# A change to a kernel

A Trainium2 kernel in raw Bass. Each change is traced through the code before it is run; then its result is given, and at the end why.

## The inputs

From the reference program:

~~~python
D_MODEL = 1024
BATCH = 1
SEQ = 512
DEPTH = 1
DEC_BATCH = 1
DEC_SEQ = 64
PAST_LEN = 512
CHUNK = 64
WINDOW = 128
WIN_CHUNKS = WINDOW // CHUNK
ATTN_HEADS = 8
ATTN_KV_HEADS = 2
ATTN_GROUP = ATTN_HEADS // ATTN_KV_HEADS
ATTN_HEAD_DIM = 64
RET_HEADS = 4
RET_KEY_DIM = 128
RET_VALUE_DIM = 256
RET_ROPE_BASE = 10000.0
FFN_HIDDEN = ((8 * D_MODEL + 3 * 256 - 1) // (3 * 256)) * 256
PLE_DIM = 256
NORM_EPS = 1e-6
GN_EPS = 1e-5
IN_SIZES = (ATTN_HEADS * ATTN_HEAD_DIM, ATTN_KV_HEADS * ATTN_HEAD_DIM, ATTN_KV_HEADS * ATTN_HEAD_DIM,
            RET_HEADS * RET_KEY_DIM, RET_HEADS * RET_KEY_DIM, RET_HEADS * RET_VALUE_DIM,
            RET_HEADS * RET_VALUE_DIM, D_MODEL, D_MODEL)
D_IN = sum(IN_SIZES)
kernel_name = 'swa_sink_retention_hybrid_stream_step'
_drawn_inputs = setup_inputs
def setup_inputs(seed: int = 0) -> dict:
    key = jax.random.key(seed)
    ks = jax.random.split(key, 24)
    f32 = jnp.float32
    n_win = min(WINDOW, PAST_LEN)
    def nrm(k, shape, scale):
        return jax.random.normal(k, shape, f32) * scale
    def gain(k):
        return 1.0 + nrm(k, (DEPTH, D_MODEL), 0.01)
    return {
        'x_prompt': nrm(ks[0], (BATCH, SEQ, D_MODEL), 1.0),
        'x_sample': nrm(ks[1], (DEC_BATCH, DEC_SEQ, D_MODEL), 1.0),
        'p_prompt': nrm(ks[2], (DEPTH, BATCH, SEQ, PLE_DIM), 1.0),
        'p_sample': nrm(ks[3], (DEPTH, DEC_BATCH, DEC_SEQ, PLE_DIM), 1.0),
        'cache_attn_k': nrm(ks[4], (DEPTH, DEC_BATCH, n_win, ATTN_KV_HEADS, ATTN_HEAD_DIM), 1.0),
        'cache_attn_v': nrm(ks[5], (DEPTH, DEC_BATCH, n_win, ATTN_KV_HEADS, ATTN_HEAD_DIM), 1.0),
        'state_ret': nrm(ks[6], (DEPTH, DEC_BATCH, RET_HEADS, RET_KEY_DIM, RET_VALUE_DIM), 0.5),
        'g_mix_pre': gain(ks[7]),
        'w_in': nrm(ks[8], (DEPTH, D_MODEL, D_IN), D_MODEL ** -0.5),
        'attn_sinks': nrm(ks[9], (DEPTH, ATTN_HEADS), 1.0),
        'w_branch_attn': nrm(ks[10], (DEPTH, ATTN_HEADS * ATTN_HEAD_DIM, D_MODEL), (ATTN_HEADS * ATTN_HEAD_DIM) ** -0.5),
        'w_branch_ret': nrm(ks[11], (DEPTH, RET_HEADS * RET_VALUE_DIM, D_MODEL), (RET_HEADS * RET_VALUE_DIM) ** -0.5),
        'w_out': nrm(ks[12], (DEPTH, D_MODEL, D_MODEL), D_MODEL ** -0.5),
        'g_mix_post': gain(ks[13]),
        'g_ffn_pre': gain(ks[14]),
        'w_ffn_gate': nrm(ks[15], (DEPTH, D_MODEL, FFN_HIDDEN), D_MODEL ** -0.5),
        'w_ffn_up': nrm(ks[16], (DEPTH, D_MODEL, FFN_HIDDEN), D_MODEL ** -0.5),
        'w_ffn_down': nrm(ks[17], (DEPTH, FFN_HIDDEN, D_MODEL), FFN_HIDDEN ** -0.5),
        'g_ffn_post': gain(ks[18]),
        'w_ple_proj': nrm(ks[19], (DEPTH, PLE_DIM, D_MODEL), PLE_DIM ** -0.5),
        'w_ple_gate': nrm(ks[20], (DEPTH, D_MODEL, D_MODEL), D_MODEL ** -0.5),
    }
def setup_inputs(seed=0):
    import zlib
    import numpy as np
    out = dict(_drawn_inputs(seed))
    spreads = {}
    factors = {'g_mix_pre': 3.462,
     'attn_sinks': 8.0,
     'g_mix_post': 6.909,
     'g_ffn_pre': 7.156,
     'g_ffn_post': 8.0}
    for name, (base, spread) in spreads.items():
        noise = np.random.default_rng([zlib.crc32(name.encode()), seed]).standard_normal(out[name].shape)
        drawn = base * np.exp(spread * noise) if base else spread * noise
        out[name] = __import__('jax').numpy.asarray(drawn.astype(out[name].dtype))
    for name, factor in factors.items():
        out[name] = (out[name] * factor).astype(out[name].dtype)
    return out
~~~

## The kernel

This version passes the check below. Parts that the changes do not touch are left out, as marked.

~~~python
from contextlib import ExitStack
import numpy as np
import concourse.bass as bass
from concourse import mybir
F32 = mybir.dt.float32
F32R = mybir.dt.float32r
ALU = mybir.AluOpType
ACT = mybir.ActivationFunctionType
P = 128
D = 1024
SEQ, DEC = 512, 64
ROWS = SEQ + DEC
HALF = ROWS // 2
PADROWS = ROWS + 64
RT = PADROWS // P
KD = D // P
HEADS, KV, HD = 8, 2, 64
GROUP = HEADS // KV
KW = 2 * P
RH, RK, RV = 4, 128, 256
EV = RV // P
# ... lines 22 to 44 left out
T_ID = 0
# ... lines 46 to 85 left out
def span(start, size):
    return slice(start, start + size) if isinstance(start, int) else bass.ds(start, size)
def wait(eng, sem, value):
    if not (isinstance(value, int) and value <= 0):
        eng.wait_ge(sem, value)
PLACES = [
    [("att", "A", 0), ("ret", "A", 0)],
    [("att", "N", 0)],
    [("ret", "B", 0), ("ret", "A", 1), ("ret", "N", 0)],
    [("att", "B", 0), ("ret", "C", 0)],
    [("att", "C", 0), ("ret", "B", 1), ("ret", "A", 2), ("ret", "N", 1)],
    [("ret", "C", 1), ("att", "A", 1)],
    [("ret", "B", 2), ("ret", "A", 3), ("ret", "N", 2)],
    [("ret", "C", 2), ("att", "N", 1)],
    [("att", "B", 1), ("ret", "B", 3), ("ret", "A", 4), ("ret", "N", 3)],
    [("ret", "C", 3), ("att", "C", 1)],
    [("ret", "B", 4), ("ret", "N", 4), ("v", None, 0)],
    [("ret", "C", 4), ("v", None, 1)],
]
# ... lines 105 to 110 stand in the diff
    if isinstance(b, int) and b == RH:
        return DEC, 0, P + DEC, {0: P, 1: DEC}
    return P, 0, KW, {0: P, 1: P}
GROUPS = (range(0, 8), range(8, 15), range(15, 22))
PLAIN = 3
QUART = KD // 2 * P
HT, HP = 3, HALF // 3
# ... lines 118 to 122 left out
def group_of(i):
    return next(g for g, tiles in enumerate(GROUPS) if i in tiles)
def down_tiles(n):
    return len(GROUPS[n // KD])
def event_order():
    def both(kind, cs):
# ... lines 129 to 134 left out
    for g, tiles in enumerate(GROUPS):
# ... lines 136 to 142 left out
    for g, tiles in enumerate(GROUPS):
# ... lines 144 to 150 left out
def weight_places():
# ... lines 152 to 154 left out
    for n, u in enumerate(use_order()):
# ... lines 156 to 161 left out
        size = 1 if u[0] == "prod" else 2
# ... lines 163 to 184 left out
RAW, LOADS, RAW_FREED = raw_places()
def bank_turns():
    bank, turn = {}, {}
# ... lines 188 to 201 left out
        bank[e], turn[e] = b, used[b]
# ... lines 203 to 212 left out
S_STEP = {PS1: 0, PS2: 1, PS4: 2, PS3: 3}
def encoder_layer(nc, x_p, x_s, p_p, p_s, cache_k, cache_v, state_in, g_mix_pre, w_in, sinks_in,
                  w_ba, w_br, w_out, g_mix_post, g_ffn_pre, w_fg, w_fu, w_fd, g_ffn_post, w_pp, w_pg,
                  table_in, scratch, y_p, y_s, k_p, v_p, r_p, k_s, v_s, r_s):
    with ExitStack() as ctx:
        base = (nc.sbuf_base + 63) // 64 * 64
        cursor = [base]
        def place(name, shape, dt=F32, at=None):
            size = int(np.prod(shape[1:])) * 4
# ... lines 222 to 230 left out
        ident = tab[:, T_ID:T_ID + P]
# ... lines 232 to 241 left out
        zt = place("zt", [P, 2, ROWS])
# ... lines 243 to 259 left out
        o_ret = place("o_ret", [P, KD, ROWS], at=c_at)
# ... lines 261 to 279 left out
        prob = place("prob", [P, GROUP, KW])
        prob_t = place("prob_t", [P, 2, GROUP * P])
# ... lines 282 to 287 left out
        vr = place("vr", [P, 2, RT, RV])
        gr = place("gr", [P, 2, EV, ROWS])
# ... lines 290 to 293 left out
        o_norm = place("o_norm", [P, 2, RV])
# ... lines 295 to 329 left out
        yt = place("yt", [P, 2, HALF])
        y_row = place("y_row", [P, 4, HT, P])
# ... lines 332 to 348 left out
        kept = place("kept", [P, 4, HALF], at=kept_at)
        up = place("up", [P, ROWS], at=sq_at)
        mb = place("mb", [P, ROWS], at=e_at + slab)
        assert e_at + slab + ROWS * 4 <= split_at
# ... lines 353 to 360 stand in the diff
        x_in = [sem(f"x_in{q}") for q in range(QUARTERS)]
        p_in = sem("p_in")
        cache_in = sem("cache_in")
        loaded = [sem(f"loaded{s}") for s in range(4)]
# ... lines 365 to 380 left out
        v_t, v_rows = sem("v_t"), sem("v_rows")
        sg_ready, g_ready = sem("sg_ready"), sem("g_ready")
        att_staged, cache_staged, att_score, att_top, att_exp, att_den, att_prob, att_t = (
            sem("att_staged"), sem("cache_staged"), sem("att_score"), sem("att_top"), sem("att_exp"), sem("att_den"),
            sem("att_prob"), sem("att_t"))
        att_t0, att_t1, att_pv, att_out = sem("att_t0"), sem("att_t1"), sem("att_pv"), sem("att_out")
        ret_kst, ret_qd, ret_A, ret_sd, ret_kd = (
            sem("ret_kst"), sem("ret_qd"), sem("ret_A"), sem("ret_sd"), sem("ret_kd"))
        ret_B, ret_state, ret_mom, ret_grstd, ret_norm, ret_C, ret_gated = (
            sem("ret_B"), sem("ret_state"), sem("ret_mom"), sem("ret_grstd"), sem("ret_norm"),
            sem("ret_C"), sem("ret_gated"))
        state_in_s, state_p_out, state_s_out = sem("state_in_s"), sem("state_p_out"), sem("state_s_out")
# ... lines 393 to 405 left out
        y_ready, y_t, y_rows = sem("y_ready"), sem("y_t"), sem("y_rows")
# ... lines 407 to 410 left out
        CREDIT = 1
# ... lines 412 to 423 left out
        side = [small[:, 1024 + 512 * h:1536 + 512 * h] for h in range(2)]
# ... lines 425 to 434 left out
        def gate_raw(c):
            if c < 4:
                return raw_of(RAW[("gate", c)])
            s = QUARTER[("gate", c)] // 2
            return (wlo_raw if s < 2 else wlo2_raw)[:, s % 2, :]
        def gate_high(c):
            return gate_hi[c // 2][:, c % 2, :] if c < 4 else hi_of(QUARTER[("gate", c)])
        def gate_low(c):
            if c < 4:
                s = RAW[("gate", c)]
                return (raw_lo if s < 2 else raw2_lo)[:, s % 2, :]
            return lo_of(QUARTER[("gate", c)])
        def t_full(t):
# ... lines 448 to 453 stand in the diff
            def load(vs, parts):
                v, s = vs
                wait(sp, lo_ready, 2 * v + s - 1)
                assert len(parts) == 2
                for dst, src in parts:
                    sp.dma_start(dst, src).then_inc(loaded[s], 16)
            def columns(vs, view, col, k0=0, ks=KD):
                first = (ks + 1) // 2
                s = vs[1]
                slot = raw[:, s, :].rearrange("p (k n) -> p k n", n=P)
                load(vs, [(slot[:, 0:first, :], view[:, k0:k0 + first, span(col, P)]),
                          (slot[:, first:ks, :], view[:, k0 + first:k0 + ks, span(col, P)])])
            def q_columns(vs, j):
                slot = raw[:, vs[1], :].rearrange("p (k n) -> p k n", n=P)
                load(vs, [(slot[:, :, 0:HD], wi[:, :, span(C_QA + HD * j, HD)]),
                          (slot[:, :, HD:P], wi[:, :, span(C_QA + HD * (j + GROUP), HD)])])
# ... lines 470 to 472 left out
            def x_quarter(q):
# ... lines 474 to 476 left out
                sp.dma_start(x_row[0:DEC, RT - 1, cols], x_s[0][:, cols]).then_inc(x_in[q], 16)
# ... lines 478 to 501 left out
            def load_two(u, view, col, k0=0, ks=KD):
# ... lines 503 to 508 left out
                first = (ks + 1) // 2
# ... lines 510 to 548 left out
        def _(pe):
            def products(s, a, ks, rhs_h, rhs_l, first, last, tile_at):
                ins = None
                for n, k in enumerate(ks):
                    at = tile_at(k)
                    for m, (w, x) in enumerate(((whi, rhs_h), (whi, rhs_l), (wlo, rhs_h))):
                        for hf in range(2):
                            ins = nc.tensor.matmul(
# ... lines 557 to 559 left out
            def run_unit(vs, wa, rhs, ks=KD, k0=0, first=True, last=True, ready=None,
# ... lines 561 to 566 left out
                if between is not None:
                    for part in (range(ks // 2), range(ks // 2, ks)):
                        ins = products(s, a, part, lambda k: rh_[:, k, :], lambda k: rl_[:, k, :],
# ... lines 570 to 572 left out
                elif ready is None:
                    ins = products(s, a, range(ks), lambda k: rh_[:, k0 + k, :], lambda k: rl_[:, k0 + k, :],
                                   first, last, lambda k: k * P)
                else:
                    for k in range(ks):
                        ready(k0 + k)
                        ins = products(s, a, [k], lambda k: rh_[:, k0 + k, :], lambda k: rl_[:, k0 + k, :],
                                       first and k == 0, last and k == ks - 1, lambda k: k * P)
                ins.then_inc(unit_done, 1)
            def run_pair(units, jobs, rhs, ready, lag, before=None, tail=None):
                for step in range(KD + lag):
                    for n, k in ((0, step), (1, step - lag)):
# ... lines 585 to 594 left out
                        ins = products(s, a, [k], lambda k: rhs[0][:, k, :], lambda k: rhs[1][:, k, :],
# ... lines 596 to 600 left out
            def row_factor(n):
                pe.wait_ge(rstd_ready, n + 1)
                for r in range(RT):
                    size = P if r < RT - 1 else DEC
                    ins = nc.tensor.matmul(small[:, r * P:r * P + size], rstd[0:size, r:r + 1].to_broadcast([size, P]),
# ... lines 606 to 612 left out
            def x_transposes(k):
# ... lines 614 to 619 left out
                src, col = (x_row, k * P) if k < KD else (p_row, (k - KD) * P)
                for r in range(RT):
                    size = P if r < RT - 1 else DEC
                    ins = nc.tensor.transpose(small[:, at + r * P:at + r * P + size],
                                              src[0:size, r, col:col + P], ident[0:size, 0:size])
                ins.then_inc(xt_psum, 1)
# ... lines 626 to 643 left out
            vt_tmp = prob[:, 0:3, :].rearrange("p j n -> p (j n)")
            for r in range(RT):
                size = P if r < RT - 1 else DEC
                nc.tensor.transpose(att[0:size, r * P:(r + 1) * P], vt_tmp[:, r * P:r * P + size], ident)
            nc.tensor.transpose(small[:, 1024:1152], kt[:, P + SEQ - P:P + SEQ], ident)
            nc.tensor.transpose(small[0:DEC, 1152:1280], kt[:, P + SEQ:P + ROWS], ident)
            nc.tensor.transpose(small[:, 1664:1664 + 4 * KD], g_row[:, :], ident[0:4 * KD, 0:4 * KD])
            nc.tensor.matmul(small[:, 1728:1728 + HEADS], ones[0:1, :], sink_row[0:1, :], start=True, stop=True)
            nc.tensor.transpose(small[:, 1536:1664], ck_row[:, :], ident).then_inc(kv_t, 1)
            for n in (2, 3):
                run_unit(unit(U_Q + n), unit(J_Q + n), (xh, xl))
            def att_piece(piece, p, b):
                n = 2 * b + p
                nq, k0, k1, tiles = block_size(b)
                if piece == "A":
                    if isinstance(b, int) and b == 0 and p == 0:
                        pe.wait_ge(va_rows, 2)
                    pe.wait_ge(att_staged, b + 1)
                    if isinstance(b, int) and b == RH:
                        pe.wait_ge(cache_staged, 1)
                    wait(pe, att_out, n)
                    wait(pe, v_rows, 2 * b)
                    for j in range(2):
                        for g in range(KV):
                            slot = 2 * g + j
                            ins = nc.tensor.matmul(att[0:nq, slot * KW + k0:slot * KW + k1],
                                                   q_st[64 * g:64 * g + 64, 2 * p + j, 0:nq],
                                                   k_st[64 * g:64 * g + 64, k0:k1], start=True, stop=True)
                    ins.then_inc(att_score, 1)
                elif piece == "B":
                    pe.wait_ge(att_prob, n + 1)
# ... lines 675 to 682 stand in the diff
                    pe.wait_ge(att_t1, n + 1)
                    for t, nk in tiles.items():
                        for g in range(KV):
                            ins = nc.tensor.matmul(att[64 * g:64 * g + 64, 0:2 * nq], v_st[0:nk, t, 64 * g:64 * g + 64],
                                                   prob_t[0:nk, t, 2 * g * nq:2 * (g + 1) * nq],
                                                   start=t == min(tiles), stop=t == 1)
                    ins.then_inc(att_pv, 1)
            def ret_piece(piece, c, r, slot):
                n = 5 * r + c
                if piece == "A":
                    pe.wait_ge(ret_sd, n + CREDIT)
                    pe.wait_ge(ret_kd, n + CREDIT)
                    pe.wait_ge(ret_gated, 5 * r + max(0, c - 1) + CREDIT)
                    pe.wait_ge(rotated, 2 * r + 2)
                    pe.wait_ge(ret_kst, n + 1 + CREDIT)
                    nc.tensor.matmul(ret_s, rk_st[:, c % 2, :], qr[:, slot, c * P:(c + 1) * P] if isinstance(slot, int)
                                     else qr[:, bass.ds(slot, 1), c * P:(c + 1) * P].rearrange("p a n -> p (a n)"),
                                     start=True, stop=True)
                    nc.tensor.transpose(ret_kt, rk_st[:, c % 2, :], ident).then_inc(ret_A, 1)
                elif piece == "B":
                    pe.wait_ge(ret_sd, n + 1 + CREDIT)
                    pe.wait_ge(ret_kd, n + 1 + CREDIT)
                    pe.wait_ge(ret_qd, n + 1 + CREDIT)
                    pe.wait_ge(ret_state, n + CREDIT)
                    pe.wait_ge(ret_norm, n + CREDIT)
                    pe.wait_ge(v_rows, 2 * r + 2)
                    v = vr[:, slot, c, :] if isinstance(slot, int) else \
                        vr[:, bass.ds(slot, 1), c, :].rearrange("p a n -> p (a n)")
                    if c == RT - 1:
                        pe.wait_ge(state_in_s, 16 * (r + 1))
                    nc.tensor.matmul(ret_o, s_dec[:, c % 2, :], v, start=True, stop=c == 0)
                    if c > 0:
                        nc.tensor.matmul(ret_o, q_dec[:, c % 2, :], (state_s if c == RT - 1 else state_p)[:, :],
                                         start=False, stop=True)
                    nc.tensor.matmul(ret_dl, k_dec[:, c % 2, :], v, start=True, stop=True).then_inc(ret_B, 1)
                elif piece == "C":
                    pe.wait_ge(ret_norm, n + 1 + CREDIT)
                    pe.wait_ge(ret_gated, n + CREDIT)
# ... lines 721 to 727 stand in the diff
                pe.wait_ge(acc_free[a], w + 1)
# ... lines 729 to 737 stand in the diff
                        att_piece(piece, c, b)
                    elif kind == "ret" and r is not None:
                        ret_piece(piece, c, r, slot)
                    elif kind == "v" and h is not None:
# ... lines 742 to 758 left out
            merge(U_MRG, J_MRG, 4, 0, ready=(lambda k: pe.wait_ge(branch_lo, k + 1),
                                             lambda k: pe.wait_ge(branch_lo, GROUP + k + 1)))
# ... lines 761 to 796 left out
            def half_unit(kind, c, h, x_h, x_l, ks=KD, ready=None, hooks={}):
# ... lines 798 to 800 left out
                for k in range(ks):
                    if ready is not None:
                        ready(k)
                    ins = triple(e, weight((kind, c), k), x_h[:, k, cols(h)], x_l[:, k, cols(h)], k == 0, k == ks - 1)
# ... lines 805 to 808 left out
            def several(kind, jobs, x_h, x_l, ks=KD, ready=None, hooks={}):
                for k in range(ks):
                    if ready is not None:
                        ready(k)
                    for c, h in jobs:
# ... lines 814 to 817 left out
                        ins = triple(e, weight((kind, c), k), x_h[:, k, cols(h)], x_l[:, k, cols(h)], k == 0, k == ks - 1)
# ... lines 819 to 822 left out
            def half_sums_of(h, ready):
                pe.wait_ge(*ready)
                for i in range(HT):
                    at = h * HALF + i * HP
                    ins = nc.tensor.matmul(side[h][0:HP, HALF + i:HALF + i + 1], sqacc[:, at:at + HP], ones[:, 0:1],
                                           start=True, stop=True)
                ins.then_inc(half_sums[h], 1)
            def half_factor(h, n):
                pe.wait_ge(half_rstd[h], n + 1)
                for i in range(HT):
                    ins = nc.tensor.matmul(side[h][:, i * HP:(i + 1) * HP],
# ... lines 834 to 854 left out
            def ple_units(cs):
                for c in cs:
                    for h in range(2):
                        e = ("ple", c, h)
                        open_bank(e)
                        for k in range(KP):
                            at = slice(c * P, (c + 1) * P)
                            ins = triple(e, (whi_p[:, k, at], wlo_p[:, k, at]), ph[:, k, cols(h)], pl[:, k, cols(h)],
# ... lines 863 to 879 left out
            def product(i, t):
# ... lines 881 to 886 left out
                for k in range(KD // 2):
                    ins = triple(e, weight(e, k), x_h[:, k, :], x_l[:, k, :], k == 0, k == KD // 2 - 1)
# ... lines 889 to 891 left out
            for g, tiles in enumerate(GROUPS):
                for i in tiles:
# ... lines 894 to 896 left out
                c0, ks = KD * g, len(tiles)
                several("down", ((c0, 0), (c0, 1)), fh, fl, ks, ready=lambda k: f_wait(tiles[k]))
# ... lines 899 to 902 left out
                half_unit("down", c, 0, fh, fl, ks)
            half_unit("down", c0 + 4, 1, fh, fl, ks, hooks={4: lambda: half_sums_of(0, (sq_added, 24))})
            half_unit("down", c0 + 5, 1, fh, fl, ks, hooks={1: lambda: half_factor(0, 2)})
            half_unit("down", c0 + 6, 1, fh, fl, ks)
            half_unit("down", c0 + 7, 1, fh, fl, ks)
            def y_transposes(n):
# ... lines 909 to 916 stand in the diff
            several("gate", ((2, 0), (3, 0)), yh, yl, hooks={0: lambda: half_factor(1, 2)})
            several("gate", ((0, 1), (1, 1)), yh, yl, ready=lambda k: pe.wait_ge(y_lo, 3 * KD + k + 1),
                    hooks={5: lambda: y_transposes(0)})
            several("gate", ((2, 1), (3, 1)), yh, yl, hooks={1: lambda: y_transposes(1), 3: lambda: y_transposes(2),
                                                             5: lambda: y_transposes(3)})
            half_unit("gate", 4, 0, yh, yl, hooks={1: lambda: y_transposes(4), 4: lambda: y_transposes(5)})
            half_unit("gate", 4, 1, yh, yl, hooks={1: lambda: y_transposes(6), 3: lambda: y_transposes(7),
                                                   5: lambda: y_transposes(8)})
            for c in range(5, KD):
                for h in range(2):
                    half_unit("gate", c, h, yh, yl, hooks={4: lambda: y_transposes(2 * c + h - 1)})
# ... lines 928 to 930 left out
        def _(act):
            def split_hi(vs, n=KD * P):
                v, s = vs
                act.wait_ge(loaded[s], 32 * (v + 1))
                wait(act, unit_done, 2 * v + s - 1)
                nc.scalar.activation(whi[:, s, 0:n], raw[:, s, 0:n], ACT.Copy).then_inc(hi_ready, 1)
            def settled():
                act.sem_inc(act_passed, 1)
            act.dma_start(ident, table_in[:, T_ID:T_ID + P]).then_inc(ident_in, 16)
            act.dma_start(g_row[0:KD, :], g_mix_pre[0].rearrange("(k p) -> k p", p=P)).then_inc(gain_in, 16)
            for s_ in (state_p_out, state_s_out):
                act.sem_inc(s_, 16 * CREDIT)
            def row_squares(r):
                size = P if r < RT - 1 else DEC
                for q in range(QUARTERS):
                    act.wait_ge(x_in[q], 32)
                wait(act, squares_ready, r)
                nc.scalar.activation(square[0:size, :], x_row[0:size, r, :], ACT.Square,
                                     accum_out=rowsum[0:size, r:r + 1]).then_inc(squares_ready, 1)
# ... lines 950 to 961 left out
            def row_factor(n):
                act.wait_ge(bcast_done, n + 1)
                nc.scalar.activation(rb[:, :], small[:, 0:ROWS], ACT.Copy).then_inc(rb_ready, 1)
# ... lines 965 to 967 left out
            for k in range(KP):
                act.wait_ge(xt_copied, KD + k + 1)
                nc.scalar.activation(ph[:, k, :], (ta, tb)[k][:, :], ACT.Copy).then_inc(ph_ready, 1)
# ... lines 971 to 973 left out
            nc.scalar.activation(va[0:DEC, RT, :], att[0:DEC, SEQ:SEQ + P], ACT.Copy).then_inc(va_rows, 1)
            nc.scalar.activation(k_row[:, 0, :], small[:, 1024:1152], ACT.Copy)
            nc.scalar.activation(k_row[0:DEC, 1, :], small[0:DEC, 1152:1280], ACT.Copy).then_inc(kv_rows, 1)
            split_hi(unit(U_HEAD))
            split_hi(unit(U_HEAD + 1))
            def att_piece(piece, p, b):
                n = 2 * b + p
                nq, k0, k1, tiles = block_size(b)
                if piece == "A":
                    act.wait_ge(att_top, n + 1)
                    for j in range(GROUP):
                        nc.scalar.activation(prob[0:nq, j, k0:k1], prob[0:nq, j, k0:k1], ACT.Exp,
# ... lines 986 to 996 stand in the diff
                    settled()
                    nc.scalar.activation(o_att[:, 2 * p:2 * p + 2, span(P * b, nq)], src, ACT.Copy).then_inc(att_out, 1)
            def head_job(t, h):
                w, a = unit(J_HEAD + t, 6, h)
                if t in (0, 2):
                    act.wait_ge(acc_free[a], w + 1)
                    m = 2 * h + t // 2
                    wait(act, rotated, m)
                    wait(act, g_ready, m)
                    nc.scalar.activation(tb[0:64, :], zt[64:128, a, :], ACT.Copy)
                    nc.scalar.activation(tb[64:128, :], zt[0:64, a, :], ACT.Copy).then_inc(swap_ready, 1)
                elif t in (1, 5):
                    act.wait_ge(acc_free[a], w + 1)
                    m = 2 * h + t // 5
                    wait(act, g_ready, m)
                    act.wait_ge(rotated, m + 1)
                    nc.scalar.activation(tb[:, :], zt[:, a, :], ACT.Sigmoid).then_inc(sg_ready, 1)
            def state_piece(piece, c, r):
                if piece == "A" and c == 1:
                    act.wait_ge(state_s_out, 16 * (r + CREDIT))
# ... lines 1017 to 1019 left out
                elif piece == "B" and c >= RT - 2:
                    out, st, done = ((r_p, state_p, state_p_out), (r_s, state_s, state_s_out))[c - (RT - 2)]
                    act.wait_ge(ret_state, 5 * r + c + 1 + CREDIT)
                    settled()
                    act.dma_start(out[0, 0, span(r, 1)].rearrange("a d e -> d (a e)"), st[:, :]).then_inc(done, 16)
# ... lines 1025 to 1039 left out
            def gate(w, a, dst):
# ... lines 1041 to 1048 left out
            def branch_parts(tiles):
                for k in tiles:
                    dst, src = (ah[:, k, :], o_att[:, k, :]) if k < GROUP else \
# ... lines 1052 to 1241 left out
            def product_out(i, t, first, last):
# ... lines 1243 to 1251 left out
                if t == PS3:
                    for p in (PA1, PS4):
                        gate = ("prod", i, p)
# ... lines 1255 to 1275 left out
            def down_square(c, h):
                e = ("down", 2 * KD + c, h)
                act.wait_ge(bank_read[BANK[e]], TURN[e] + 1)
                if c == 0:
                    dst = sqacc[:, cols(h)]
                else:
                    n = SQUARES.index((c, h))
                    act.wait_ge(sq_added, len(SQUARES) + max(n - 1, 0))
                    dst = sq_out[:, n % 2, :]
                nc.scalar.activation(dst, wd[:, c, cols(h)], ACT.Square).then_inc(sq_ready, 1)
# ... lines 1286 to 1308 left out
            def gate_out(n):
                e = Y_ORDER[n]
                act.wait_ge(pe_done, EVENT[e])
                wait(act, y_ready, n - 1)
                nc.scalar.activation(tb[:, cols(n % 2)], bank_of(e), ACT.Sigmoid).then_inc(bank_read[BANK[e]], 1)
                if e[2] == 1 and e[1] < 4:
                    gate_operand(e[1] + 4)
# ... lines 1316 to 1322 stand in the diff
            for n in range(4):
                y_rows_out(n)
                gate_out(n + 4)
            y_rows_out(4)
            y_rows_out(5)
# ... lines 1328 to 1336 left out
        def _(dve):
            def settled():
                dve.sem_inc(dve_passed, 1)
# ... lines 1340 to 1344 left out
            def row_factor(n, src, done):
                dve.wait_ge(done[0], done[1])
                nc.vector.tensor_scalar(rowvar[:, 0:RT], src, 1.0 / D, EPS, ALU.mult, ALU.add).then_inc(var_ready, 1)
# ... lines 1348 to 1352 left out
            nc.vector.tensor_copy(gains[:, 0:KD], small[:, 1536:1536 + KD]).then_inc(gain_ready, 1)
# ... lines 1354 to 1417 left out
            def att_piece(piece, p, b):
                n = 2 * b + p
                nq, k0, k1, tiles = block_size(b)
                if piece == "A":
# ... lines 1422 to 1425 left out
                    for j in range(GROUP):
                        nc.vector.tensor_tensor_reduce(
                            out=prob[0:nq, j, k0:k1], in0=att[0:nq, j * KW + k0:j * KW + k1], in1=mcol, scale=SCALE,
                            scalar=sinks[0:nq, sink_of(p, j):sink_of(p, j) + 1], op0=ALU.add, op1=ALU.max,
                            accum_out=top[0:nq, j:j + 1]).then_inc(dve_top, 1)
                    dve.wait_ge(dve_top, 6 * n + 4)
                    nc.vector.tensor_scalar(neg_top[0:nq, :], top[0:nq, :], -1.0, None, ALU.mult).then_inc(dve_top, 1)
                    dve.wait_ge(dve_top, 6 * n + 5)
                    pair = sinks[0:nq, :].rearrange("p (g j) -> p g j", g=KV)[:, :, 2 * p:2 * p + 2]
                    nc.vector.tensor_tensor(top[0:nq, :].rearrange("p (g j) -> p g j", g=KV), pair,
                                            neg_top[0:nq, :].rearrange("p (g j) -> p g j", g=KV), ALU.add).then_inc(att_top, 1)
                elif piece == "N":
                    dve.wait_ge(att_exp, n + 1)
                    nc.vector.tensor_tensor(den[0:nq, :], den[0:nq, :], sink_exp[0:nq, :], ALU.add).then_inc(dve_top, 1)
                    dve.wait_ge(dve_top, 6 * n + 6)
                    nc.vector.reciprocal(den[0:nq, :], den[0:nq, :]).then_inc(att_den, 1)
                    dve.wait_ge(att_den, n + 1)
                    for j in range(GROUP):
                        ins = nc.vector.tensor_scalar(prob[0:nq, j, k0:k1], prob[0:nq, j, k0:k1], den[0:nq, j:j + 1], None,
                                                      ALU.mult)
# ... lines 1446 to 1452 stand in the diff
                n = 5 * r + c
                at, size = row_tile(c)
                if piece == "A":
                    dve.wait_ge(ret_B, n + 1 + CREDIT - earlier_use(c))
                    q = qr[:, span(slot, 1), c * P:(c + 1) * P].rearrange("p a n -> p (a n)")
                    nc.vector.tensor_tensor(q_dec[:, c % 2, :], q, tab[:, span(T_QD + P * r, P)], ALU.mult).then_inc(ret_qd, 1)
                    dve.wait_ge(ret_A, n + 1 + CREDIT)
                    nc.vector.tensor_tensor(s_dec[:, c % 2, :], ret_s, tab[:, span(T_DEC + P * r, P)], ALU.mult).then_inc(ret_sd, 1)
                    nc.vector.tensor_scalar(k_dec[:, c % 2, :], ret_kt, tab[:, span((T_KDS if c == RT - 1 else T_KD) + r, 1)],
                                            None, ALU.mult).then_inc(ret_kd, 1)
                elif piece == "B":
                    dve.wait_ge(ret_B, n + 1 + CREDIT)
                    if c == 0:
                        dve.wait_ge(state_p_out, 16 * (r + CREDIT))
                        nc.vector.tensor_scalar(state_p[:, :], ret_dl, 1.0, None, ALU.mult).then_inc(ret_state, 1)
                    else:
                        st, gl = (state_s, T_GLS) if c == RT - 1 else (state_p, T_GL)
                        nc.vector.scalar_tensor_tensor(st[:, :], st[:, :], tab[:, span(gl + r, 1)], ret_dl,
                                                       ALU.mult, ALU.add).then_inc(ret_state, 1)
                    nc.vector.bn_stats(stats[:, 0:6], ret_o).then_inc(dve_ret, 1)
# ... lines 1473 to 1477 left out
                elif piece == "N":
                    dve.wait_ge(ret_grstd, n + 1 + CREDIT)
                    dve.wait_ge(ret_C, n + 1 + CREDIT - earlier_use(c))
                    nc.vector.tensor_scalar(o_norm[:, c % 2, :], ret_o, moments[:, 0:1], grstd[:, 0:1],
                                            ALU.subtract, ALU.mult).then_inc(ret_norm, 1)
# ... lines 1483 to 1491 stand in the diff
                if t in (1, 3):
                    wait(dve, g_ready, 2 * h + t // 3)
                scaled_out(zt[:, a, :], w, a, U_HEAD + t + 6 * h)
            def rotate(t, h, slot):
                m = 2 * h + t // 2
                dve.wait_ge(swap_ready, m + 1)
                nc.vector.tensor_tensor(tb[:, :], tb[:, :], rot[:, 1, :], ALU.mult).then_inc(dve_rot, 1)
                dve.wait_ge(dve_rot, m + 1)
                dve.wait_ge(cos_ready, m + 1)
                if not isinstance(h, int):
                    dve.wait_ge(ret_A, 5 * (h - 1) + CREDIT)
                    dve.wait_ge(ret_kst, 5 * (h - 1) + CREDIT)
                dst = (qr if t == 0 else kr)[:, span(slot, 1), 0:ROWS].rearrange("p a n -> p (a n)")
                nc.vector.tensor_tensor(dst, ta[:, :], tb[:, :], ALU.add).then_inc(rotated, 1)
            def v_out(e, h, slot):
# ... lines 1507 to 1516 stand in the diff
                    if kind == "att":
                        att_piece(piece, c, b)
                    elif kind == "ret" and r is not None:
                        ret_piece(piece, c, r, rslot)
# ... lines 1521 to 1533 left out
            def branch_parts(tiles):
                for k in tiles:
                    dst, hi, src = (al[:, k, :], ah[:, k, :], o_att[:, k, :]) if k < GROUP else \
                        (rl[:, k - GROUP, :], rh[:, k - GROUP, :], o_ret[:, k - GROUP, :])
                    dve.wait_ge(branch_hi, k + 1)
                    nc.vector.tensor_tensor(dst, src, hi.bitcast(F32), ALU.subtract).then_inc(branch_lo, 1)
            for t in range(8):
# ... lines 1541 to 1545 left out
                wait(dve, gate_sig[a], t // 2)
# ... lines 1547 to 1552 left out
            def gated(u, j, per, c, n, slot, col):
# ... lines 1554 to 1556 left out
                gate = sig[:, span(slot, 1), n, :].rearrange("p a (h n) -> p (a h) n", h=2)
# ... lines 1558 to 1562 left out
            def merged_lo(c):
                dve.wait_ge(m_hi, c + 1)
                dst = ml[:, span(c, 1), :].rearrange("p a n -> p (a n)")
# ... lines 1566 to 1599 left out
            def lo(u):
                dve.wait_ge(hi_ready, MADE[u])
                q = QUARTER[u]
                dst, high = lo_of(q), hi_of(q).bitcast(F32)
                if u[0] != "prod":
                    n = (down_tiles(u[1]) if u[0] == "down" else KD) * P
                    src = raw_of(RAW[u])
                else:
                    n = QUART
                    if u[2] in (PA0, PA1):
                        src = raw_of(RAW[("prod", u[1], 0)])[:, (0 if u[2] == PA0 else QUART):]
                    elif u[2] == PB1:
                        src = raw_of(RAW[("prod", u[1], 1)])[:, QUART:]
                    else:
                        src = s_sum[:, S_STEP[u[2]], :]
# ... lines 1615 to 2071 left out
~~~

## The check

Each version is built for the chip and then run in the instruction-level simulator with its race detector on. The run must end, and the outputs must be finite and agree with the reference within bounds. A version can fail by a data race, a semaphore race, a deadlock, NaN or inf, wrong values, a read of memory that it has not written, or a refusal by the build. The simulator fills memory that was never written with NaN and refuses most reads of bytes that still belong to an earlier tile.

## Change 1, to the kernel above

~~~diff
--- before.py
+++ after.py
@@ -105,6 +105,7 @@
 BRANCH_TILES = (0, 5, 10, GROUP + KD)
 def earlier_use(c):
     return 1 if c == 0 else 2
+TILE = P // 2
 def block_size(b):
     if isinstance(b, int) and b == 0:
         return P, P, KW, {1: P}
@@ -353,8 +354,9 @@
         acc = ctx.enter_context(nc.psum_tensor("acc", [P, 2, 2, 512], F32))
         small = ctx.enter_context(nc.psum_tensor("small", [P, 2048], F32))
         att = small[:, 0:1024]
-        ret_s, ret_kt, ret_ot = small[:, 1024:1152], small[:, 1152:1280], small[:, 1280:1536]
-        ret_o, ret_dl = small[:, 1536:1792], small[:, 1792:2048]
+        ret_o, ret_s = small[:, 1024:1280], small[:, 1280:1408]
+        ret_dl, ret_kt = small[:, 1536:1792], small[:, 1792:1920]
+        ret_ot = [small[:, 1408 + 512 * u:1536 + 512 * u] for u in range(2)]
         tables_in = sem("tables_in")
         gains_in = sem("gains_in")
         ident_in, gain_in = sem("ident_in"), sem("gain_in")
@@ -448,6 +450,12 @@
             return (t_low_part if t < 2 else t_high_part)[:, t % 2]
         def halves(ap):
             return ap.rearrange("p (h n) -> p h n", h=2)
+        def prob_half(u, tiles):
+            t0 = min(tiles)
+            return prob_t[:, t0:, :].rearrange("p t (j n) -> p (t j) n", n=P)[:, :, TILE * u:TILE * (u + 1)]
+        def att_half(u, tiles):
+            at = GROUP * min(tiles) * TILE
+            return att[:, 512 * u + at:512 * (u + 1)].rearrange("p (j n) -> p j n", n=TILE)
         block = ctx.enter_context(nc.Block())
         @block.sync
         def _(sp):
@@ -675,8 +683,14 @@
                     pe.wait_ge(att_top, n + 1)
                     for t, nk in tiles.items():
                         for j in range(GROUP):
-                            ins = nc.tensor.transpose(att[0:nk, t * 512 + j * nq:t * 512 + (j + 1) * nq],
-                                                      prob[0:nq, j, t * P:t * P + nk], ident[0:nq, 0:nq])
+                            if nq < P:
+                                ins = nc.tensor.transpose(att[0:nk, t * 512 + j * nq:t * 512 + (j + 1) * nq],
+                                                          prob[0:nq, j, t * P:t * P + nk], ident[0:nq, 0:nq])
+                                continue
+                            for u in range(2):
+                                at, rows = 512 * u + (GROUP * t + j) * TILE, slice(TILE * u, TILE * (u + 1))
+                                ins = nc.tensor.transpose(att[:, at:at + TILE], prob[rows, j, t * P:(t + 1) * P],
+                                                          ident[rows, rows])
                     ins.then_inc(att_t, 1)
                 elif piece == "C":
                     pe.wait_ge(att_t0, n + 1)
@@ -721,7 +735,10 @@
                     pe.wait_ge(ret_sd, 5 * r + min(c + 2, RT) + CREDIT)
                     pe.wait_ge(ret_kd, 5 * r + min(c + 2, RT) + CREDIT)
                     for e in range(EV):
-                        ins = nc.tensor.transpose(ret_ot[:, e * P:(e + 1) * P], o_norm[:, c % 2, e * P:(e + 1) * P], ident)
+                        for u in range(1 if c == RT - 1 else 2):
+                            rows = slice(TILE * u, TILE * (u + 1))
+                            ins = nc.tensor.transpose(ret_ot[u][:, e * TILE:(e + 1) * TILE],
+                                                      o_norm[rows, c % 2, e * P:(e + 1) * P], ident[rows, rows])
                     ins.then_inc(ret_C, 1)
             def v_transposes(e, h):
                 w, a = unit(J_HEAD + (3, 4)[e], 6, h)
@@ -729,9 +746,13 @@
                 wait(pe, v_rows, 2 * h + e)
                 pe.wait_ge(att_t1, 2 * h + 2)
                 pe.wait_ge(att_out, 2 * h + 2)
-                for r in range(RT - 1):
-                    nc.tensor.transpose(att[:, r * P:(r + 1) * P], zt[:, a, r * P:(r + 1) * P], ident)
-                nc.tensor.transpose(att[0:DEC, SEQ:SEQ + P], zt[:, a, SEQ:ROWS], ident).then_inc(v_t, 1)
+                for r in range(RT):
+                    size = P if r < RT - 1 else DEC
+                    for u in range(2):
+                        at, cells = 512 * u + r * TILE, slice(TILE * u, TILE * (u + 1))
+                        ins = nc.tensor.transpose(att[0:size, at:at + TILE], zt[cells, a, r * P:r * P + size],
+                                                  ident[cells, cells])
+                ins.then_inc(v_t, 1)
             def pieces(place, h, b, r, slot):
                 for kind, piece, c in PLACES[place]:
                     if kind == "att":
@@ -909,8 +930,10 @@
                 pe.wait_ge(y_ready, n + 1)
                 wait(pe, y_rows, n - 1)
                 for i in range(HT):
-                    ins = nc.tensor.transpose(side[n % 2][0:HP, i * P:(i + 1) * P],
-                                              yt[:, n % 2, i * HP:(i + 1) * HP], ident)
+                    for u in range(2):
+                        at, cells = 256 * (n % 2) + i * TILE, slice(TILE * u, TILE * (u + 1))
+                        ins = nc.tensor.transpose(side[u][0:HP, at:at + TILE], yt[cells, n % 2, i * HP:(i + 1) * HP],
+                                                  ident[cells, cells])
                 ins.then_inc(y_t, 1)
             several("gate", ((0, 0), (1, 0)), yh, yl, ready=lambda k: pe.wait_ge(y_lo, 2 * KD + k + 1),
                     hooks={5: lambda: half_sums_of(1, (sq_added, 28))})
@@ -986,11 +1009,12 @@
                                              bias=neg_top[0:nq, j:j + 1], accum_out=den[0:nq, j:j + 1])
                     nc.scalar.activation(sink_exp[0:nq, :], top[0:nq, :], ACT.Exp).then_inc(att_exp, 1)
                 elif piece == "B":
-                    if 0 in tiles:
-                        act.wait_ge(att_t, n + 1)
-                        nc.scalar.activation(prob_t[:, 0, 0:GROUP * nq], att[:, 0:GROUP * nq], ACT.Copy).then_inc(att_t0, 1)
+                    act.wait_ge(att_t, n + 1)
+                    if nq < P:
+                        dst, src = prob_t[:, 0, 0:GROUP * nq], att[:, 0:GROUP * nq]
                     else:
-                        act.sem_inc(att_t0, 1)
+                        dst, src = prob_half(0, tiles), att_half(0, tiles)
+                    nc.scalar.activation(dst, src, ACT.Copy).then_inc(att_t0, 1)
                 elif piece == "C":
                     act.wait_ge(att_pv, n + 1)
                     src = att[:, 0:2 * nq].rearrange("p (j n) -> p j n", j=2)
@@ -1316,7 +1340,8 @@
             def y_rows_out(n):
                 act.wait_ge(y_t, n + 1)
                 wait(act, y_out[n % 4], Y_BEFORE[n])
-                nc.scalar.activation(y_row[0:HP, n % 4, :, :].rearrange("p i n -> p (i n)"), side[n % 2][0:HP, 0:HT * P],
+                both = small[0:HP, 1024:2048].rearrange("p (u q i n) -> p q i u n", u=2, q=2, n=TILE)
+                nc.scalar.activation(y_row[0:HP, n % 4, :, :].rearrange("p i (u n) -> p i u n", u=2), both[:, n % 2, 0:HT],
                                      ACT.Copy).then_inc(y_rows, 1)
             for n in range(4):
                 gate_out(n)
@@ -1446,7 +1471,11 @@
                     ins.then_inc(att_prob, 1)
                 elif piece == "B":
                     dve.wait_ge(att_t, n + 1)
-                    nc.vector.tensor_copy(prob_t[0:tiles[1], 1, 0:GROUP * nq], att[0:tiles[1], 512:512 + GROUP * nq]).then_inc(att_t1, 1)
+                    if nq < P:
+                        dst, src = prob_t[0:tiles[1], 1, 0:GROUP * nq], att[0:tiles[1], 512:512 + GROUP * nq]
+                    else:
+                        dst, src = prob_half(1, tiles), att_half(1, tiles)
+                    nc.vector.tensor_copy(dst, src).then_inc(att_t1, 1)
             def row_tile(c):
                 return (c * P, P if c < RT - 1 else DEC)
             def ret_piece(piece, c, r, slot):
@@ -1483,9 +1512,9 @@
                 elif piece == "C":
                     dve.wait_ge(ret_C, n + 1 + CREDIT)
                     dve.wait_ge(g_ready, 2 * r + 2)
-                    dst = o_ret[:, span(EV * r, EV), at:at + size]
-                    src = ret_ot.rearrange("p (e n) -> p e n", e=EV)[:, :, 0:size]
-                    gate = gr[:, span(slot, 1), :, at:at + size].rearrange("p a e n -> p (a e) n")
+                    dst = o_ret[:, span(EV * r, EV), at:at + size].rearrange("p e (u n) -> p e u n", n=TILE)
+                    src = small[:, 1024:2048].rearrange("p (u e n) -> p e u n", u=2, n=TILE)[:, 6:6 + EV, 0:size // TILE, :]
+                    gate = gr[:, span(slot, 1), :, at:at + size].rearrange("p a e (u n) -> p (a e) u n", n=TILE)
                     nc.vector.tensor_tensor(dst, src, gate, ALU.mult).then_inc(ret_gated, 1)
             def job_out(t, h):
                 w, a = unit(J_HEAD + t, 6, h)
@@ -1507,10 +1536,10 @@
                 dve.wait_ge(v_t, 2 * h + e + 1)
                 if not isinstance(h, int):
                     dve.wait_ge(ret_B, 5 * (h - 1) + CREDIT)
-                dst = vr[:, span(slot, 1), :, e * P:(e + 1) * P].rearrange("p a r n -> p (a r) n")
-                nc.vector.tensor_scalar(dst[:, 0:RT - 1, :], att[:, 0:512].rearrange("p (r n) -> p r n", n=P), 1.0, None,
-                                        ALU.mult)
-                nc.vector.tensor_scalar(dst[0:DEC, RT - 1, :], att[0:DEC, SEQ:SEQ + P], 1.0, None,
+                dst = vr[:, span(slot, 1), :, e * P:(e + 1) * P].rearrange("p a r (u n) -> p (a r) u n", u=2)
+                src = att.rearrange("p (u r n) -> p r u n", u=2, n=TILE)
+                nc.vector.tensor_scalar(dst[:, 0:RT - 1, :, :], src[:, 0:RT - 1, :, :], 1.0, None, ALU.mult)
+                nc.vector.tensor_scalar(dst[0:DEC, RT - 1, :, :], src[0:DEC, RT - 1, :, :], 1.0, None,
                                         ALU.mult).then_inc(v_rows, 1)
             def pieces(place, h, b, r, slot, rslot):
                 for kind, piece, c in PLACES[place]:
~~~

### Trace

**Step 1. The hunks.**
- `TILE = P // 2` = 64 is new.
- PSUM map. `small` is 2048 fp32, so four banks. `ret_o` 1024:1280, `ret_s` 1280:1408 and `ret_ot[0]` 1408:1536 now lie in bank 2. `ret_dl` 1536:1792, `ret_kt` 1792:1920 and `ret_ot[1]` 1920:2048 lie in bank 3. Before, bank 2 held `ret_s, ret_kt, ret_ot` and bank 3 held `ret_o, ret_dl`.
- `prob_half` and `att_half` are new views of `prob_t` and `att` by half u.
- PE `att_piece` B: each 128-row transpose becomes two 64-row ones, half u into att bank u.
- PE `ret_piece` C: the same split into `ret_ot[u]`; only u=0 for c=4.
- `v_transposes`: halves into `att` at 512u+64r.
- `y_transposes`: halves into `side[u]` at 256(n%2)+64i, where `side[n%2]` took all before.
- ACT B, ACT `y_rows_out`, DVE att B, DVE ret C and `v_out`: reads follow the new layout. For block 0 ACT now copies rather than `sem_inc`.
- No wait is added. `act.sem_inc(att_t0, 1)` goes, and a copy increments `att_t0` in its place.

**Step 2. Attention transposes.** For a full block, t=0..1, j=0..3, `at` = 512u + (4t+j)*64, so u=0 covers 0..511 and u=1 covers 512..1023. Input `prob[rows, j, ...]` and `ident[rows, rows]` both start at partition 64u. The PSUM page of the Trainium skill says that two row tiles must not write one bank at the same time; here row half u writes only bank u. Block 0 has tiles {1: P}: `at` starts at 512u+256, and `att_half` computes `at = GROUP * 1 * 64` = 256, which matches. `prob_half` starts from t0=1 and writes cells [64u, 64u+64) of each (t j), which is query order. The block with nq=64 keeps the old layout on both sides. PE piece C waits on `att_t0` and `att_t1`, so both halves land first. This closes.

**Step 3. v.** For r=0..4, `at` = 512u+64r reaches at most 512u+320. `v_out` reads `"p (u r n) -> p r u n"` with r=8 and takes 0:4 on all partitions and r=4 on `0:DEC`. Its writer covers exactly those: `att[0:size, at:at+TILE]` with size 64 at r=4. Output cell order is u then n, the value columns. The waits on `att_t1` and `att_out` stand before the writes. Both operands have three free dims. No fault here.

**Step 4. Indices of ret C.** The DVE view has u=2, e=8, n=64; entries 6:8 are columns 384..511 of each bank, that is 1408:1536 and 1920:2048. The PE writes `ret_ot[u][:, e*64:(e+1)*64]`, the same cells. For c=4, `0:size // TILE` takes u=0 only, and only that was written. Source, gate and destination have e, u, n: three free dims. Addresses are right; what remains is which accesses share a bank.

**Step 5. Do the new bank neighbours stay apart in time?** The PSUM page says that a PE write and a VectorE or ScalarE access to one bank and quadrant collide even at disjoint columns, and that the semaphore guard must go by bank.

The waits of the code follow the old map. PE C waits `ret_sd` and `ret_kd` up to `min(c + 2, RT)`, though `ret_ot` shares no byte with `ret_s` or `ret_kt`; that guarded the old bank 2. PE A waits `ret_gated, 5 * r + max(0, c - 1)`, for the same bank.

Take r=0. Place 3 ends with C(0), place 4 is att C(0), then B(1). PE C(0) increments `ret_C`. DVE C(0) then reads `small[:, 1024:2048]...[:, 6:8]`, banks 2 and 3, and increments `ret_gated`. PE B(1), n=1, waits:
- `ret_sd`, `ret_kd`, `ret_qd` at 2+CREDIT, from DVE A(1) in place 2, earlier than DVE C(0);
- `ret_state` and `ret_norm` at 1+CREDIT, from DVE B(0) and N(0), both in place 2;
- `v_rows`, which concerns v and not `ret_gated`.

Then it writes `ret_o` (bank 2) and `ret_dl` (bank 3). Does the att C(0) between them help? It waits `att_t0` and `att_t1`; `att_t1` comes from DVE att B in place 3, which the table lists before ret C(0). So it does not cover the read either. Nothing makes PE B(1) follow DVE C(0). Under the old map the read was in bank 2 and the write in bank 3, so the missing wait did no harm.

**Step 6. A middle trip and the last one.** Place 5 is C(1), then att A(1); place 6 starts with B(2). PE att A(1) waits `att_staged`, `att_out` and `v_rows`, none of which counts DVE C(1). B(2), n=2, waits `ret_norm` 2+CREDIT, which is N(1) of place 4. It is unordered again. For c=4, B(4) in place 10 against DVE C(3) in place 9: the `att C` between waits `att_t1` of place 8, and `state_in_s` is a load. Unordered as well.

**Step 7. PE A against DVE B.** Place 2 runs PE B(0), then A(1). DVE B(0) waits `ret_B`, then reads `ret_dl` (bank 3) and `ret_o` (bank 2). PE A(1) waits `ret_sd` and `ret_kd` 1+CREDIT (DVE A(0), earlier), `ret_gated` 0+CREDIT, `rotated`, and `ret_kst` 2+CREDIT. It then writes `ret_s` in bank 2 and `ret_kt` in bank 3. The producer of `ret_kst` is left out, so an order through it cannot be excluded from the print; none of the other waits follows DVE B(0). This is a second likely collision, not needed for the finding.

**Step 8. y rows.** PE `y_transposes(n)` waits `y_ready` n+1 and `wait(pe, y_rows, n - 1)`, so ACT rows out 0..n-2 are done. ACT `y_rows_out(n-1)` may still be reading. It now reads `both[:, n % 2, 0:HT]` over u, banks 2 and 3, and transposes n write `side[0]` and `side[1]`, the same banks. Columns differ (256 apart), banks do not. Could `y_ready` order it? For n=4 it needs at most `gate_out(4)`, and ACT runs `y_rows_out(3)` only after `gate_out(6)`. So transposes 4 and rows out 3 are unordered. Before, n%2 chose the bank and this depth of two was sound.

`y_transposes(0)` also newly writes `side[1]` 0:192, where `half_factor(1, 2)` left its 288 columns. Its reader is left out, so this stays open.

**Step 9. Other kinds of failure.** No increment count changes: `att_t0` still rises by one per piece, `y_t`, `v_t` and `ret_C` by one. No new wait cycle appears. The row-half transposes are legal operands, and every read cell has a writer, so a build refusal or an uninitialised read is not indicated.

**Step 10. Weighing.** The layout arithmetic is right throughout, but the bank map and the waits no longer agree. The earliest certain case is DVE C(0) against PE B(1) in banks 2 and 3, unordered on every schedule by the printed lines. A(c+1) against DVE B(c) may come earlier still, and y rows come later. The forecast is a reported PSUM bank conflict between the PE's write and another engine's read.

Verdict before the run: it fails with a data race (chance of passing: 9 in 100).

### Result

The version failed with a data race.

~~~text
PsumBankConflict: PSUM bank conflict (core 0): DVE READ(small) and the earlier PE WRITE(small) both use PSUM bank 7, partitions 0-31, and nothing orders them: the earlier instruction is PE instruction #772 and engine DVE is only synchronized with PE instructions through #770.
Prior Instruction I-1669 :  PE Matmult out=[dt.float32@small_set+1792:[[2048, 128], [1, 128]]] in=[dt.float32@tab_49_set:[[1936, 128], [1, 128]], dt.float32@rk_st_100_set+128:[[256, 128], [1, 128]]] start_tensor_calc=True stop_tensor_calc=True is_transpose=True tile_size=(128, 128) tile_position=(0, 0)  update:S[ret_A]++1
Current Instruction I-9577 : DVE TensorScalarPtr wait:S[state_p_out]>=R[DVE_tmp_9574] out=[dt.float32@state_p_105_set:[[256, 128], [1, 256]]] in=[dt.float32@small_set+1536:[[2048, 128], [1, 256]], 1] op0=AluOpType.mult reverse0=False op1=AluOpType.bypass reverse1=False apply_transpose=False is_tensor_scalar_addr=False is_scalar_tensor_tensor=False is_tensor_tensor_scan=False negate_second_output=False  update:S[ret_state]++1
~~~

## Trying a fix

Step 7 found this pair: PE A(1) writes `ret_kt` at 1792 while DVE B(0), I-9577, reads `ret_dl` at 1536. PE needs `ret_state`, with `ret_kt` kept off `ret_o`'s bank, since N(0) follows DVE A(1). Steps 5, 6 and 8 name the same slip elsewhere; mended too.

~~~diff
--- before.py
+++ after.py
@@ -355,7 +355,7 @@
         small = ctx.enter_context(nc.psum_tensor("small", [P, 2048], F32))
         att = small[:, 0:1024]
-        ret_o, ret_s = small[:, 1024:1280], small[:, 1280:1408]
-        ret_dl, ret_kt = small[:, 1536:1792], small[:, 1792:1920]
-        ret_ot = [small[:, 1408 + 512 * u:1536 + 512 * u] for u in range(2)]
+        ret_s, ret_kt = small[:, 1024:1152], small[:, 1280:1408]
+        ret_dl, ret_o = small[:, 1408:1664], small[:, 1792:2048]
+        ret_ot = [small[:, 1152 + 512 * u:1280 + 512 * u] for u in range(2)]
         tables_in = sem("tables_in")
         gains_in = sem("gains_in")
@@ -710,4 +710,5 @@
                     pe.wait_ge(rotated, 2 * r + 2)
                     pe.wait_ge(ret_kst, n + 1 + CREDIT)
+                    pe.wait_ge(ret_state, n + CREDIT)
                     nc.tensor.matmul(ret_s, rk_st[:, c % 2, :], qr[:, slot, c * P:(c + 1) * P] if isinstance(slot, int)
                                      else qr[:, bass.ds(slot, 1), c * P:(c + 1) * P].rearrange("p a n -> p (a n)"),
@@ -718,4 +719,5 @@
                     pe.wait_ge(ret_kd, n + 1 + CREDIT)
                     pe.wait_ge(ret_qd, n + 1 + CREDIT)
+                    pe.wait_ge(ret_gated, n + CREDIT)
                     pe.wait_ge(ret_state, n + CREDIT)
                     pe.wait_ge(ret_norm, n + CREDIT)
@@ -729,5 +731,8 @@
                         nc.tensor.matmul(ret_o, q_dec[:, c % 2, :], (state_s if c == RT - 1 else state_p)[:, :],
                                          start=False, stop=True)
-                    nc.tensor.matmul(ret_dl, k_dec[:, c % 2, :], v, start=True, stop=True).then_inc(ret_B, 1)
+                    for e in range(EV):
+                        ins = nc.tensor.matmul(ret_dl[:, e * P:(e + 1) * P], k_dec[:, c % 2, :], v[:, e * P:(e + 1) * P],
+                                               start=True, stop=True)
+                    ins.then_inc(ret_B, 1)
                 elif piece == "C":
                     pe.wait_ge(ret_norm, n + 1 + CREDIT)
@@ -931,8 +936,6 @@
                 wait(pe, y_rows, n - 1)
                 for i in range(HT):
-                    for u in range(2):
-                        at, cells = 256 * (n % 2) + i * TILE, slice(TILE * u, TILE * (u + 1))
-                        ins = nc.tensor.transpose(side[u][0:HP, at:at + TILE], yt[cells, n % 2, i * HP:(i + 1) * HP],
-                                                  ident[cells, cells])
+                    ins = nc.tensor.transpose(side[n % 2][0:HP, i * P:(i + 1) * P],
+                                              yt[:, n % 2, i * HP:(i + 1) * HP], ident)
                 ins.then_inc(y_t, 1)
             several("gate", ((0, 0), (1, 0)), yh, yl, ready=lambda k: pe.wait_ge(y_lo, 2 * KD + k + 1),
@@ -1341,6 +1344,5 @@
                 act.wait_ge(y_t, n + 1)
                 wait(act, y_out[n % 4], Y_BEFORE[n])
-                both = small[0:HP, 1024:2048].rearrange("p (u q i n) -> p q i u n", u=2, q=2, n=TILE)
-                nc.scalar.activation(y_row[0:HP, n % 4, :, :].rearrange("p i (u n) -> p i u n", u=2), both[:, n % 2, 0:HT],
+                nc.scalar.activation(y_row[0:HP, n % 4, :, :].rearrange("p i n -> p (i n)"), side[n % 2][0:HP, 0:HT * P],
                                      ACT.Copy).then_inc(y_rows, 1)
             for n in range(4):
@@ -1514,5 +1516,5 @@
                     dve.wait_ge(g_ready, 2 * r + 2)
                     dst = o_ret[:, span(EV * r, EV), at:at + size].rearrange("p e (u n) -> p e u n", n=TILE)
-                    src = small[:, 1024:2048].rearrange("p (u e n) -> p e u n", u=2, n=TILE)[:, 6:6 + EV, 0:size // TILE, :]
+                    src = small[:, 1024:2048].rearrange("p (u e n) -> p e u n", u=2, n=TILE)[:, 2:2 + EV, 0:size // TILE, :]
                     gate = gr[:, span(slot, 1), :, at:at + size].rearrange("p a e (u n) -> p (a e) u n", n=TILE)
                     nc.vector.tensor_tensor(dst, src, gate, ALU.mult).then_inc(ret_gated, 1)
~~~

PE A now writes only bank 2, behind `ret_state`; N keeps `ret_o` in bank 3, so no cycle arises. `ret_gated` puts B behind the previous DVE C. `ret_dl` straddles 1536 and has one matmul per bank. Only the y lines return to `side[n % 2]`, because a tighter `y_rows` wait could deadlock against the left-out ACT order. The six regions still fill 1024 columns. The remaining risk is a left-out reader that assumes the old banks. Chance of passing: 85 in 100.

The patched version passed the check.

The run confirms the whole patch, not any hunk alone, and it was not run on a chip. The reported pair is cured, and the rest of the bank split stays. Given up are the row-half split of the y transposes, the overlap of PE A with the previous DVE B up to its `ret_state` increment, and the overlap of PE B with the previous DVE C. That a tighter `y_rows` wait could deadlock was a guess at left-out ACT lines.

## Why change 1 failed

The PSUM page of the Trainium skill sets the rule: accesses of two engines to one bank and quadrant must be ordered, even at disjoint columns. Before the change `ret_kt` at 1152:1280 and `ret_dl` at 1792:2048 lay in different banks, so PE A needed no wait for DVE B. On a chip, where the two overlap, the page measures `PSUM_COLLISION` and wrong data in the colliding read.

The trace in hindsight. Step 7 named the reported pair but filed it as "a second likely collision", because the producer of `ret_kst` is left out. The message settles that doubt: nothing orders the two.

Step 10 leaned on Step 5, DVE C(0) against PE B(1). Its "unordered on every schedule" rests on the printed lines, with the PE's unit loop around the pieces left out. The run stopped at the pair of Step 7 and did not report that one. The patched version adds `ret_gated, n + CREDIT` to B, so the pair is ordered there.

Step 8's fault is absent from the patched version too, because each y transposition again writes one bank chosen by `n % 2`. That also restores the old order of use for `side[1]`, so its `half_factor` doubt was not put to a test.

Step 1's "No wait is added" is false: ACT's `act.wait_ge(att_t, n + 1)` now also runs for block 0, where the old code skipped it. That wait does not bear on the fault.

To carry over. When PSUM regions are moved between banks, list for each bank every engine that touches it and find, for each cross-engine pair that shares a quadrant of the bank, the wait or chain of waits that orders them, since waits that sufficed under the old map may not count the new neighbour.
